# A change to a kernel

A Trainium2 kernel in raw Bass. Each change is traced through the code before it is run; then its result is given, and at the end why.

## The inputs

From the reference program:

~~~python
D_MODEL = 1024
BATCH = 1
SEQ = 256
DEPTH = 2
GRID_W = 64
CTX_LEN = 256
MIX_WIDTH = D_MODEL
N_BRANCH = 3
EPS = 1e-6
ROPE_THETA = 10000.0
SSD_HEAD_DIM = 64
SSD_HEADS = MIX_WIDTH // SSD_HEAD_DIM
SSD_GROUPS = 4
SSD_HPG = SSD_HEADS // SSD_GROUPS
SSD_STATE = 128
SSD_CONV = 5
SSD_CHUNK = 128
SSD_CONV_DIM = MIX_WIDTH + 2 * SSD_GROUPS * SSD_STATE
SSD_PROJ = MIX_WIDTH + SSD_CONV_DIM + 2 * SSD_HEADS
RWKV_HEAD_DIM = 64
RWKV_HEADS = MIX_WIDTH // RWKV_HEAD_DIM
RWKV_DECAY_LORA = 64
RWKV_AAA_LORA = 64
RWKV_GATE_LORA = 128
RWKV_GN_EPS = 64e-5
RWKV_PROJ = 3 * MIX_WIDTH + RWKV_DECAY_LORA + RWKV_AAA_LORA + RWKV_GATE_LORA
RWKV_SPLITS = [MIX_WIDTH, 2 * MIX_WIDTH, 3 * MIX_WIDTH, 3 * MIX_WIDTH + RWKV_DECAY_LORA, 3 * MIX_WIDTH + RWKV_DECAY_LORA + RWKV_AAA_LORA]
NA_HEAD_DIM = 64
NA_HEADS = MIX_WIDTH // NA_HEAD_DIM
NA_ROWS = 8
NA_COLS = 16
NA_QBLK = 16
NA_PROJ = 3 * MIX_WIDTH
GATE_PROJ = N_BRANCH * D_MODEL
MOE_GROUPS = 4
MOE_EXPERTS_PER_GROUP = 4
~~~

The reference program's inputs, by name, type and shape:

~~~text
x: float32 [1, 256, 1024]
c: float32 [1, 1024]
ctx: float32 [1, 256, 1024]
c_ctx: float32 [1024]
w_mod: float32 [2, 1024, 6144]
b_mod: float32 [2, 6144]
norm1_w: float32 [2, 1024]
norm2_w: float32 [2, 1024]
w_in: float32 [2, 1024, 12576]
ssd_conv_w: float32 [2, 5, 2048]
ssd_conv_b: float32 [2, 2048]
ssd_dt_bias: float32 [2, 2, 16]
ssd_a_log: float32 [2, 2, 16]
ssd_d: float32 [2, 16]
ssd_norm_w: float32 [2, 1024]
rwkv_mu: float32 [2, 3328]
rwkv_w0: float32 [2, 2, 1024]
rwkv_w2: float32 [2, 2, 64, 1024]
rwkv_a0: float32 [2, 2, 1024]
rwkv_a2: float32 [2, 2, 64, 1024]
rwkv_g2: float32 [2, 128, 1024]
rwkv_k_k: float32 [2, 1024]
rwkv_k_a: float32 [2, 1024]
rwkv_r_k: float32 [2, 16, 64]
rwkv_ln_w: float32 [2, 1024]
rwkv_ln_b: float32 [2, 1024]
na_rpb: float32 [2, 16, 15, 31]
w_branch: float32 [2, 3, 1024, 1024]
w_out: float32 [2, 1024, 1024]
moe_w_group: float32 [2, 1024, 4]
moe_b_group: float32 [2, 4]
moe_w_expert: float32 [2, 1024, 16]
moe_b_expert: float32 [2, 16]
moe_w_gate: float32 [2, 16, 1024, 768]
moe_w_up: float32 [2, 16, 1024, 768]
moe_w_down: float32 [2, 16, 768, 1024]
final_norm_w: float32 [1024]
~~~

## The kernel

This version passes the check below. Parts that the changes do not touch are left out, as marked.

~~~python
from collections import namedtuple
from contextlib import ExitStack, contextmanager
import numpy as np
import concourse.bass as bass
from concourse import mybir
F32 = mybir.dt.float32
ALU = mybir.AluOpType
ACT = mybir.ActivationFunctionType
AX = mybir.AxisListType
P = 128
D = 1024
KT = D // P
LC = 256
TT = 512
NT = TT // P
# ... lines 16 to 19 left out
GROUPS = 4
# ... lines 21 to 77 left out
    before = (j[:, None] < j[None]).astype(np.float32)
# ... lines 79 to 102 left out
    def __init__(self, eng, sem, turn=0, per=0, before=0):
        self.eng, self.sem, self.base, self.per, self.n = eng, sem, turn * per if per else 0, per, before
        self.before = before
# ... lines 106 to 133 left out
def const(k, name):
    at, n = CONSTS[name]
    return k.const[:, at:at + n]
# ... lines 137 to 139 left out
def inverse_root(k, act, rinv, sums, done):
    k.nc.scalar.activation(rinv, sums, ACT.Ln, scale=1.0 / D, bias=const(k, "eps")).then_inc(done, 1)
# ... lines 142 to 196 left out
def modulation(k):
    nc, l = k.nc, k.layer
    with ExitStack() as st:
        s = st.enter_context(phase(nc, "slab0 slab1 slab2 slab3 rows_part rows_done rows_in turned rows_free padded silu_c small rest vec "
                               "tokens square summed mean normed affine"))
        sc = st.enter_context(nc.sbuf_tensor(f"silu_c{l}", [P, KT, 32], F32))
# ... lines 203 to 233 left out
        def _(act):
# ... lines 235 to 243 left out
            nc.scalar.activation(sc[:, :, 0:2], k.cvec[:], ACT.Silu).then_inc(s.silu_c, 1)
            squares(act)
            for j in range(4):
# ... lines 247 to 249 left out
                nc.scalar.activation(rows[:, j % 2], k.bank[1 + j], ACT.Copy).then_inc(s.rows_in, 1)
# ... lines 251 to 259 left out
        def _(pe):
            def turn(j):
                pe.wait_ge(s.rows_in, j + 1)
                for q in range(4):
                    mm = nc.tensor.matmul(pm[:, 4 * j + q], rows[:, j % 2, P * q:P * q + P], const(k, "modsel"), start=True, stop=True)
                mm.then_inc(s.rows_free, 1)
            pe.wait_ge(s.silu_c, 1)
            for n in range(4):
# ... lines 268 to 275 left out
                if n == 1:
                    pe.wait_ge(s.summed, KT - 1)
                    nc.tensor.matmul(sums, const(k, "ones"), k.ssq[:], start=True, stop=True).then_inc(s.mean, 1)
# ... lines 279 to 284 left out
            pe.sem_inc(s.turned, 1)
        @block.vector
        def _(v):
            nc.vector.memset(sc[:], 0.0).then_inc(s.padded, 1)
# ... lines 289 to 298 left out
            v.wait_ge(s.turned, 1)
# ... lines 300 to 312 left out
def experts_dense(k, st, s, l, flag, t0):
# ... lines 314 to 325 left out
    def weights(sp):
        left_over = sp.value_load(flag[0:1, 0:1], min_val=0, max_val=1)
        with sp.If(left_over > 0):
            with sp.Fori(0, EXPERTS) as e:
                for f in range(HT):
# ... lines 331 to 333 left out
                    if f == 0:
                        sp.wait_ge(s.w_free, e + 1)
                        sp.dma_start(wb[:, t0:], k.d.comb[bass.ds(e, 1), t0:].to_broadcast([P, n])).then_inc(s.w0, 16)
# ... lines 337 to 395 left out
def norm_first(k, flag):
    nc, l = k.nc, k.layer
    with ExitStack() as st:
# ... lines 399 to 421 left out
        def _(pe):
            products(pe)
            for m in range(KT):
                pe.wait_ge(s.square, m + 1)
                nc.tensor.matmul(sums, const(k, "ones"), sq[:, m % 3], start=m == 0, stop=m == KT - 1).then_inc(s.summed, 1)
# ... lines 427 to 442 left out
class ModAhead:
    RING = 4
    def __init__(self, k, layer, blocks, ring, sums, turned, part, silu, selector):
        self.k, self.layer, self.first, self.n, self.ring, self.silu, self.selector = k, layer, blocks[0], len(blocks), ring, silu, selector
        self.acc, self.turned, self.tiles = sums, turned, KT * len(blocks)
        self.part = part.rearrange("p (c b n) -> p c b n", c=2, b=self.n)
        self.wv = k.d.w_mod[layer].rearrange("(kt p) c -> p kt c", p=P)
    def ask(self, sp, i, loaded, free):
        b, kt = i // KT, i % KT
        if i >= self.RING:
            sp.wait_ge(free, i - self.RING + 1)
        sp.dma_start(self.ring[:, i % self.RING], self.wv[:, kt, 1024 * (self.first + b):1024 * (self.first + b) + 1024]).then_inc(loaded[i % self.RING], 16)
    def add(self, v, do, i, loaded, free):
        nc, b, kt = self.k.nc, i // KT, i % KT
        v.wait_ge(loaded[i % self.RING], 16 * (i // self.RING + 1))
        tile = self.ring[:, i % self.RING]
        for c in range(2):
            by = self.silu[:, kt, c:c + 1]
            if kt == 0:
                do.put(nc.vector.tensor_scalar(self.acc[c], tile, by, None, ALU.mult))
            else:
                do.put(nc.vector.scalar_tensor_tensor(self.acc[c], tile, by, self.acc[c], ALU.mult, ALU.add))
        do.settle()
        v.sem_inc(free, 1)
        if kt == KT - 1:
            for c in range(2):
                do.do(nc.vector.transpose(self.turned, self.acc[c]))
                do.do(nc.vector.tensor_reduce(self.part[:, c, b], self.turned.rearrange("p (n q) -> p n q", q=32), AX.X, ALU.add))
    def sums(self, bank):
        nc = self.k.nc
        for j in range(4):
            parts = self.part.rearrange("p c b (m j) -> p j (c b m)", j=4)[:, j]
            mm = nc.tensor.matmul(bank[32 * j:32 * j + 32, 0:16 * self.n], self.selector, parts, start=True, stop=True)
        return mm
    def finish(self, do, bank, mod):
        k, nc = self.k, self.k.nc
        cols, n, m0 = k.cols[:, self.layer], 8 * self.n, 8 * self.first
        at = COLS["b_mod"][0] + m0
        for c in range(2):
            do.do(nc.vector.tensor_tensor(mod[:, m0:m0 + n, c], bank[:, n * c:n * c + n], cols[:, at:at + n], ALU.add))
        for which, (name, first) in enumerate((("norm1", 8), ("norm2", 32))):
            if first >= m0:
                for c in range(2):
                    w = cols[:, COLS[name][0]:COLS[name][0] + 8]
                    do.do(nc.vector.scalar_tensor_tensor(k.nscale[:, which, :, c], mod[:, first:first + 8, c], 1.0, w, ALU.add, ALU.mult))
# ... lines 488 to 525 left out
def ssd_mix(k, xbc, wdt, par, y, t0):
    nc, l = k.nc, k.layer
    tiles = [t for t in range(NT) if P * t >= t0]
    units = [(g, t) for g in range(GROUPS) for t in tiles]
    NU, per = len(units), len(tiles)
    chain = [[(d, ORDER[d][c]) for d in range(2)] for c in range(3)]
    slot_of = [{ORDER[d][c + 1]: c for c in range(3)} for d in range(2)]
    with ExitStack() as st:
        s = st.enter_context(phase(nc, "logits act vec summed grown xturned xtok swapped sines cosines roped bturned btok masked rates segments powers products reads "
                                       "keyed weighted state0 state1 spread shares passed scaled added diagonal skipped " + STREAM + " padded taps taps_free"))
        def sb(name, *shape):
            return st.enter_context(nc.sbuf_tensor(f"{name}{l}", [P, *shape], F32))
# ... lines 538 to 552 left out
        ident, up, low, ones = (const(k, n) for n in ("ident", "up", "low", "ones"))
        INC, REST, TOTAL = range(3)
        A, OFF, S, Y, CB = k.bank[0:2], k.bank[2], (k.bank[6], k.bank[3]), k.bank[4:6], k.bank[7]
# ... lines 556 to 563 left out
        def _(sp):
            w = k.d.w_in[l].rearrange("(kt p) c -> p kt c", p=P)
            sp.dma_start(wdt[:], w[:, :, C_DT:C_DT + 32]).then_inc(k.dt_in, 16)
            sp.dma_start(par[:], k.d.dt_par[l:l + 1].to_broadcast([P, 64])).then_inc(k.dt_in, 16)
# ... lines 568 to 574 left out
        def _(pe):
            mm, turn = nc.tensor.matmul, nc.tensor.transpose
            def states(g):
                pe.wait_ge(s.btok, g + 1)
                for c in range(3):
                    n = 3 * g + c
                    pe.wait_ge(s.keyed, n + 1)
                    if n >= 2:
                        pe.wait_ge(s.spread, n - 1)
# ... lines 584 to 586 left out
            def segments(u):
                g, t = units[u]
                pe.wait_ge(s.masked, u + 1)
# ... lines 590 to 599 left out
            def passed(u):
                g, t = units[u]
                pe.wait_ge(s.spread, 3 * g + 3)
# ... lines 603 to 608 left out
            def diagonal(u):
                pe.wait_ge(s.weighted, u + 1)
                pe.wait_ge(s.shares, u + 1)
                pe.wait_ge(s.added, u + 1)
# ... lines 613 to 643 left out
            def swapped(j):
# ... lines 645 to 648 left out
                mm(k.bank[4 + j % 2][:, 0:LC], const(k, "rope_perm"), xbc[:, 8 + f, LC:], start=True, stop=True).then_inc(s.swapped, 1)
# ... lines 650 to 711 left out
        def _(act):
# ... lines 713 to 719 left out
            def first_state(g):
                n = 3 * g
                act.wait_ge((s.state0, s.state1)[n % 2], n // 2 + 1)
                if g:
                    act.wait_ge(s.spread, n)
                if g >= 2:
                    act.wait_ge(s.passed, per * (g - 1))
                ac(H[:, g % 2, :, 0], S[n % 2].rearrange("p (d c) -> p d c", d=2), ACT.Copy).then_inc(s.spread, 1)
            def convolved(n):
# ... lines 729 to 731 left out
                ac(raw[:, n % 2, :, 2:2 + LC], three(k.bank[n % 4], 2), ACT.Copy).then_inc(s.padded, 1)
# ... lines 733 to 735 left out
            def take_x(j):
                half, t = j // 4, j % 4
                act.wait_ge(s.xturned, j + 1)
                ac(xtok[:, t, 512 * half:512 * half + 512], k.bank[(4 if half else 6) + j % 2], ACT.Copy).then_inc(s.xtok, 1)
            def take_b(g):
                act.wait_ge(s.bturned, g + 1)
                ac(btok[g].rearrange("p t n -> p (t n)"), k.bank[6 + g % 2], ACT.Copy).then_inc(s.btok, 1)
# ... lines 743 to 779 left out
        def _(pool):
            tt = nc.gpsimd.tensor_tensor
            def cosines(j):
# ... lines 783 to 785 left out
                tt(cosu[:, j % 2], xbc[:, 8 + pairs[j], LC:], const(k, "cos"), ALU.mult).then_inc(s.cosines, 1)
            def masked(u):
# ... lines 788 to 790 left out
                tt(mk[:, u % 2], tri.unsqueeze(2).to_broadcast([P, 2, 4, P]), da[:, :, t, heads(g)].unsqueeze(3).to_broadcast([P, 2, 4, P]), ALU.mult).then_inc(s.masked, 1)
            def shares(u):
# ... lines 793 to 795 left out
                tt(xd[:, u % 3], xtok[:, t, 256 * g:256 * g + 256].rearrange("p (o h c) -> p o h c", o=1, h=4).to_broadcast([P, 2, 4, 64]),
                   dt[:, :, t, heads(g)].unsqueeze(3).to_broadcast([P, 2, 4, 64]), ALU.mult).then_inc(s.shares, 1)
# ... lines 798 to 804 left out
            for u in range(NU):
                pool.wait_ge(s.xtok, 4 if units[u][0] < 2 else 8)
# ... lines 807 to 810 left out
        def _(v):
# ... lines 812 to 826 left out
            def spread(g):
                for c in range(1, 3):
                    n = 3 * g + c
                    v.wait_ge((s.state0, s.state1)[n % 2], n // 2 + 1)
                    v.wait_ge(s.spread, n)
# ... lines 832 to 836 left out
                    tt(H[:, g % 2, :, c], H[:, g % 2, :, c], S[n % 2].rearrange("p (d c) -> p d c", d=2), ALU.add).then_inc(s.spread, 1)
            def reads(u):
# ... lines 839 to 841 left out
                tt(cbm[:, u % 2], CB[:, 0:P].unsqueeze(1).to_broadcast([P, 2, P]), tri, ALU.mult).then_inc(s.reads, 1)
            def weighted(u):
# ... lines 844 to 847 left out
                tt(W[:, u % 3], E[:, u % 2].unsqueeze(1).to_broadcast([P, 2, 4, P]), cbm[:, u % 2].unsqueeze(2).to_broadcast([P, 2, 4, P]), ALU.mult)\
                    .then_inc(s.weighted, 1)
            def scaled(u):
                g, t = units[u]
                v.wait_ge(s.passed, u + 1)
                off = OFF.rearrange("p (d h c) -> p d h c", d=2, h=4)
                grow = ex[:, INC, :, t, heads(g)].unsqueeze(3).to_broadcast([P, 2, 4, 64])
                both = [d for d in range(2) if t in slot_of[d]]
                if len(both) == 2:
                    if u:
                        v.wait_ge(s.added, u)
# ... lines 859 to 864 left out
            def added(u):
                g, t = units[u]
                v.wait_ge(s.scaled, u + 1)
                if all(t in slot_of[d] for d in range(2)):
# ... lines 869 to 871 left out
                    tt(yo[:, u % 2], flat[:, 0], flat[:, 1], ALU.add).then_inc(s.added, 1)
                else:
                    v.sem_inc(s.added, 1)
            def skipped(u):
                g, t = units[u]
                v.wait_ge(s.diagonal, u + 1)
                for f in range(2):
                    x = slice(P * t, P * t + P)
                    ins = stt(y[:, 2 * g + f, x], xbc[:, 2 * g + f, x], col(k, "ssd_d", 2 * g + f), Y[u % 2][:, P * f:P * f + P], ALU.mult, ALU.add)
                ins.then_inc(s.skipped, 1)
            def bias_steps():
                v.wait_ge(s.logits, 1)
                v.wait_ge(k.dt_in, 32 * (l + 1))
                do.do(tt(lg[:], k.bank[6][:, 0:128].rearrange("p (t d h) -> p d t h", t=NT, d=2),
                         par[:, 0:32].rearrange("p (d o h) -> p d o h", d=2, o=1).to_broadcast([P, 2, NT, 16]), ALU.add))
            def decays():
# ... lines 888 to 890 left out
                do.do(tt(da[:], dt[:], par[:, 32:64].rearrange("p (d o h) -> p d o h", d=2, o=1).to_broadcast([P, 2, NT, 16]), ALU.mult))
# ... lines 892 to 900 left out
            def sines(j):
# ... lines 902 to 904 left out
                tt(rot[:, j % 2], k.bank[4 + j % 2][:, 0:LC], const(k, "sin"), ALU.mult).then_inc(s.sines, 1)
# ... lines 906 to 927 left out
            spread(0)
            reads(0)
            for u in range(NU + 1):
                if u < NU:
                    g = units[u][0]
# ... lines 933 to 935 left out
                    if u + 1 < NU:
# ... lines 937 to 940 left out
                if u < NU:
                    added(u)
                    if u % per == 1 and g + 1 < GROUPS:
                        spread(g + 1)
# ... lines 945 to 948 left out
                r = 2 * q + rr
                src = k.d.na_bias[k.layer, 2 * f + h, 3 - r:7 - r].rearrange("i c k -> c i k")
                yield bias[64 * rr:64 * rr + 64, f % 2, 2 * h + q, LC:].rearrange("p (r c) -> p r c", r=4), src
def branch_streams(k, t0):
    nc, l, y = k.nc, k.layer, k.br
    n = TT - t0
    order = [q for q in (2, 0, 3, 1) if q >= t0 // P]
    units = [(f, q) for f in range(KT) for q in order]
    NU = len(units)
    last_unit = {f: max(u for u in range(NU) if units[u][0] == f) for f in range(KT)}
# ... lines 959 to 978 stand in the diff
        w, wb = k.d.w_in[l].rearrange("(kt p) c -> p kt c", p=P), k.d.w_branch[l].rearrange("b (kt p) c -> p b kt c", p=P)
        loaded = (s.loaded0, s.loaded1)
        first = (t0, 0)
        sums = k.bank[4][:, 0:n]
        S, T, Y = k.bank[0:4], k.bank[4:6], k.bank[6:8]
        gates, projs = {0: k.bank[4:6], 2: k.bank[0:2]}, {0: k.bank[6:8], 2: k.bank[2:4]}
        gate_done, proj_done = {0: s.gate_done, 2: s.gate2_done}, {0: s.proj_done, 2: s.proj2_done}
        sig_done, merged = {0: s.sig_done, 2: s.sig2_done}, {0: s.merged, 2: s.merged2}
        def keys(q):
            return TT if q >= 2 else LC
        @block.sync
        def _(sp):
# ... lines 991 to 996 left out
            def ask_bias(f):
                for to, src in bias_rows(k, bias, f):
                    sp.dma_start(to, src).then_inc((s.bias0, s.bias1)[f % 2], 16)
            take_first_slabs(k, sp, loaded, 16)
            if l == 0:
                sp.dma_start(selector[:], k.d.selector).then_inc(s.selector, 16)
# ... lines 1003 to 1008 left out
            sp.wait_ge(s.cleared, 1)
# ... lines 1010 to 1020 left out
            for f in range(2, KT):
                sp.wait_ge(s.scored, 2 * last_unit[f - 2] + 2)
# ... lines 1023 to 1032 left out
        def _(pool):
            if l == 0:
                for i in range(ahead.RING):
                    ahead.ask(pool, i, mod_in, s.mod_free)
            nc.gpsimd.memset(bias[:], 0.0).then_inc(s.cleared, 1)
            if l == 0:
                for i in range(ahead.RING, ahead.tiles):
                    ahead.ask(pool, i, mod_in, s.mod_free)
            mask = const(k, "namask").rearrange("p (o c) -> p o c", o=1).to_broadcast([P, 4, 256])
            for f in range(KT):
                pool.wait_ge((s.bias0, s.bias1)[f % 2], 128 * (f // 2 + 1))
                dst = bias[:, f % 2, :, LC:]
                nc.gpsimd.tensor_tensor(dst, dst, mask, ALU.add).then_inc(s.added, 1)
                pool.wait_ge(s.added, f + 1)
                nc.gpsimd.tensor_scalar(dst, dst, 8.0, None, ALU.mult).then_inc(s.masked, 1)
            if l == 0:
                pool.wait_ge(s.weighed, 2 * NU)
# ... lines 1050 to 1055 left out
        def _(pe):
# ... lines 1057 to 1069 left out
            def queries_and_keys():
                for j in range(16):
# ... lines 1072 to 1076 left out
                    if j == 1:
                        pe.wait_ge(s.summed, KT - 1)
                        nc.tensor.matmul(sums, const(k, "ones"), ssq[:, t0:], start=True, stop=True).then_inc(s.sum, 1)
# ... lines 1080 to 1093 left out
            def proj(b, t):
                h, j = t // 2 % 2, t % 2
                if t >= 2:
                    pe.wait_ge(merged[b], t - 1)
                tile(projs[b][j][:, 0:n], lambda kt: merge_slab(k, h)[:, 1, kt, P * j:P * j + P], lambda kt: y[:, kt, t0:], proj_done[b])
            def scores(u):
                f, q = units[u]
                if u >= 2:
                    pe.wait_ge(s.scored, 2 * u - 2)
                for h in range(2):
                    hs = slice(64 * h, 64 * h + 64)
                    nc.tensor.matmul(S[2 * (u % 2) + h][:, 0:keys(q)], qk[hs, f, P * q:P * q + P], qk[hs, 8 + f, 0:keys(q)],
                                     start=True, stop=True).then_inc(s.scores, 1)
            def turn(j):
                _, q = units[j // 2]
                pe.wait_ge(s.exped, j + 1)
                if j >= 2:
                    pe.wait_ge(s.turned_out, j - 1)
# ... lines 1112 to 1133 stand in the diff
            pe.wait_ge(s.v_out, 8)
            gate(0, 0)
            gate(0, 1)
            pe.wait_ge(s.scaled, KT)
            for t in range(KT):
                if t == KT - 1:
                    scores(0)
                proj(0, t)
                if t + 2 < KT:
                    gate(0, t + 2)
                if l == 0 and t == 2:
                    pe.wait_ge(s.mod_sum, 1)
                    pe.wait_ge(s.selector, 16)
                    ahead.sums(k.bank[3]).then_inc(s.mod_sum, 1)
                if l == 0 and t == KT - 2:
                    pe.wait_ge(s.mod_done, 1)
            pe.wait_ge(s.sig_done, KT)
            for u in range(NU):
# ... lines 1152 to 1168 stand in the diff
                    gate(2, t + 2)
                if t == KT - 2:
                    pe.wait_ge(s.loaded0, 208)
                    for j in range(2):
                        tile(T[j], slab(0, j), lambda kt: k.h[:, kt], s.low_done)
        @block.scalar
        def _(act):
            ac = nc.scalar.activation
            def square(j):
                act.wait_ge(s.multiplied, j + 1)
# ... lines 1179 to 1190 left out
            def queries_and_keys():
                for j in range(16):
                    act.wait_ge(s.qk_done, j + 1)
                    ac(qk[:, j, first[j // 8]:], k.bank[j % 4][:, first[j // 8]:], ACT.Copy).then_inc(s.qk_out, 1)
# ... lines 1195 to 1197 left out
            def values():
                for j in range(8):
                    act.wait_ge(s.v_done, j + 1)
                    ac(vtok[:, j % 4, 512 * (j // 4):512 * (j // 4) + 512], k.bank[j], ACT.Copy).then_inc(s.v_out, 1)
            def sigmoid(b, t):
                act.wait_ge(gate_done[b], t + 1)
                if t >= 2:
                    act.wait_ge(merged[b], t - 1)
                ac(sg[:, t % 2, t0:], gates[b][t % 2][:, 0:n], ACT.Sigmoid).then_inc(sig_done[b], 1)
            def powers(j):
                _, q = units[j // 2]
                act.wait_ge(s.scored, j + 1)
                ac(sc[:, j % 4, 0:keys(q)], sc[:, j % 4, 0:keys(q)], ACT.Exp, scale=-1.0, bias=mx[:, j % 4, 0:1],
                   accum_out=mx[:, j % 4, 1:2]).then_inc(s.exped, 1)
# ... lines 1212 to 1220 stand in the diff
                    act.wait_ge(s.low_done, j + 1)
                    ac(raw[:, j, :, 1:1 + LC], three(T[j], 2), ACT.Copy).then_inc(s.low_raw, 1)
            if l == 0:
                ac(silu[:], k.cvec[:], ACT.Silu).then_inc(s.silu_c, 1)
            gate_z()
            queries_and_keys()
            if l == 0:
                act.wait_ge(s.mod_free, ahead.tiles)
            values()
            act.wait_ge(s.multiplied, KT)
# ... lines 1231 to 1234 left out
            for j in range(2 * NU):
                turned(j)
                if j + 2 < 2 * NU:
                    powers(j + 2)
            act.wait_ge(s.merged, KT)
# ... lines 1240 to 1246 left out
        def _(v):
# ... lines 1248 to 1254 left out
            def gate_and_norm():
                for j in range(KT):
# ... lines 1257 to 1260 left out
                    if l == 0 and j:
                        ahead.add(v, mod, j - 1, mod_in, s.mod_free)
# ... lines 1263 to 1266 left out
            def first_merge(t):
                v.wait_ge(s.sig_done, t + 1)
                v.wait_ge(s.proj_done, t + 1)
                tt(k.acc[:, t, t0:], sg[:, t % 2, t0:], projs[0][t % 2][:, 0:n], ALU.mult).then_inc(s.merged, 1)
# ... lines 1271 to 1277 left out
            def score(j):
                u, h = j // 2, j % 2
                f, q = units[u]
                v.wait_ge(s.scores, j + 1)
                v.wait_ge(s.masked, f + 1)
                add = bias[:, f % 2, 2 * h + q - 2] if q >= 2 else bias[:, 0, 0, 0:LC]
                if j >= 4:
                    v.wait_ge(s.turned, j - 3)
                    v.wait_ge(s.recip, j - 3)
                nc.vector.tensor_tensor_reduce(sc[:, j % 4, 0:keys(q)], S[2 * (u % 2) + h][:, 0:keys(q)], add, -0.125, 3.0e38, ALU.add, ALU.min,
                                               mx[:, j % 4, 0:1]).then_inc(s.scored, 1)
# ... lines 1289 to 1313 stand in the diff
            if l == 0:
                for i in range(KT - 1, ahead.tiles):
                    ahead.add(v, mod, i, mod_in, s.mod_free)
                v.sem_inc(s.mod_sum, 1)
            for t in range(KT - 1):
                first_merge(t)
                if l == 0 and t == 3:
                    v.wait_ge(s.mod_sum, 2)
                    ahead.finish(mod, k.bank[3], k.mod)
                    v.sem_inc(s.mod_done, 1)
            score(0)
            score(1)
            first_merge(KT - 1)
            for u in range(NU):
                if u + 1 < NU:
                    score(2 * u + 2)
                    score(2 * u + 3)
# ... lines 1331 to 1339 stand in the diff
            for t in range(KT - 1):
                second_merge(t)
            for j in range(2):
                v.wait_ge(s.low_done, 2)
                v.wait_ge(s.low_raw, j + 1)
                token_shift(nc, do, raw[:, j], three(low[:, j], 2), col(k, ("mu_wa", "mu_g")[j]))
            second_merge(KT - 1)
def rwkv_parts(k):
    place = [k.ring[:, h].rearrange("p kt c -> p (kt c)") for h in range(2)]
    parts, at = State(), 0
    parts.w3 = place[0][:, 0:3 * D].rearrange("p (j kt c) -> p j kt c", j=3, kt=KT)
    parts.low = place[0][:, 3 * D:3 * D + 2 * TT].rearrange("p (j t) -> p j t", j=2)
    sizes = (6 * (LC + 2), 2 * TT, TT, TT, 2 * P, P)
# ... lines 1353 to 1402 left out
def rwkv_heads(k, y, t0):
    nc, l = k.nc, k.layer
    n = TT - t0
    TURNS = KT
    NC = 8
# ... lines 1408 to 1411 left out
    with ExitStack() as st:
        s = st.enter_context(phase(nc, "w_in0 w_in1 w_in2 second_in dec low_in low_free passed proj rawin derived pcd mid shifted kfd wa wa_in gate gate_in kksq kkn "
                                       "normin invn sig less cen inner grown exps dsum feat rdec bonus_in bonus_d bvd bvr rpd "
                                       "tmade tok gdone nevac gevac masked xhalf xready plus oready prod0 prod1 ev_a ev_v g1 g1in p2 p2a p2v g3 g3in "
                                       "rdone rin ch0 ch1 st0 st1 y_done ysum mean_d yc sq var_d vlog root va vb "
                                       "loaded0 loaded1 gate_done proj_done sig_done product merged"))
        def sb(name, *shape):
            return st.enter_context(nc.sbuf_tensor(f"{name}{l}", [P, *shape], F32))
        parts = rwkv_parts(k)
        w3, lora, g2, raw, ld, kk, tmp, low = parts.w3, parts.lora, parts.g2, parts.raw, parts.ld, parts.kk, parts.tmp, parts.low
        rkv, cc, bb, ks = sb("rkv", 3, TT), sb("cc", 2, 2, TT), sb("bb", 2, 2, TT), sb("ks", TT)
        bv, yb = sb("bv", TT), sb("yb", TT)
        pall, pc, ln = sb("pall", KT, N_RCOL + 7), sb("pc", N_RCOL + 7), sb("ln", 2)
        half, em, gg, fixed = sb("half", 2, NC), sb("em", 2, NC), sb("gg", 2, NC), sb("fixed", 2)
        gm = sb("gm", 2, 4, NC, 64)
        second_w3 = gm[:].rearrange("p h j c t -> p (h j c t)")[:, 0:3 * D].rearrange("p (j kt c) -> p j kt c", j=3, kt=KT)
        inv = [sb(f"inv{h}", 7, NC, 64) for h in range(2)]
        bkt, ag, vt = sb("bkt", 2, 2, NC, 64), sb("ag", 2, NC, 2, 64), sb("vt", 2, NC, 64)
        rp = sb("rp", 2, NC, 64)
# ... lines 1431 to 1438 left out
        spread = lambda ap, m=NC: one(ap).to_broadcast([P, m, 64])
        eye64 = const(k, "eye64")
# ... lines 1441 to 1449 left out
        def mask(name, swapped):
            return const(k, name)[:, 64 * swapped:64 * swapped + 64]
# ... lines 1452 to 1488 left out
        def _(pe):
# ... lines 1490 to 1507 left out
            def gate_and_norm(c):
# ... lines 1509 to 1513 left out
                mm(k.bank[NORM_BANK], const(k, "headones"), tmp, start=True, stop=True).then_inc(s.kkn, 1)
# ... lines 1515 to 1547 left out
            def bonus(b, ended):
# ... lines 1549 to 1551 left out
                mm(k.bank[BONUS_BANK], const(k, "headones"), ks[:], start=True, stop=True).then_inc(s.bonus_d, 1)
# ... lines 1553 to 1689 left out
            def mean(b):
                pe.wait_ge(s.ysum, b(1, 1))
                mm(k.bank[SUM_BANK][:, 0:n], const(k, "headones"), yb[:, t0:], start=True, stop=True).then_inc(s.mean_d, 1)
            def variance(b):
                pe.wait_ge(s.sq, b(1, 1))
                mm(k.bank[SUM_BANK][:, 0:n], const(k, "headones"), yq[:, t0:], start=True, stop=True).then_inc(s.var_d, 1)
# ... lines 1696 to 1755 left out
            def proj(t):
                h, j = t // 2 % 2, t % 2
                if t >= 2:
                    pe.wait_ge(s.merged, t - 1)
# ... lines 1760 to 1798 left out
        def _(act):
            ac = nc.scalar.activation
            def keep(j, c, nth, banks=RAW_BANK):
                act.wait_ge(s.proj, nth)
                act.wait_ge(s.shifted, c(3, (3, 1, 2)[j]))
                ac(raw[:, j, segs if j == 0 else slice(0, 2), 1:1 + LC],
                   k.bank[banks[j]][:, WHOLE[j]:].rearrange("p (a c) -> p a c", c=LC), ACT.Copy).then_inc(s.rawin, 1)
# ... lines 1806 to 1816 left out
            def gate(c, at):
                act.wait_ge(s.gate, c(1, 1))
                ac(y[:, at, t0:], one(k.bank[GATE_BANK][:, 0:n]), ACT.Copy).then_inc(s.gate_in, 1)
# ... lines 1820 to 1835 left out
            def tokens(b):
                for j in range(2):
                    act.wait_ge(s.tmade, b(16, 4 * j + 4))
                    for h in range(2):
                        ac(bkt[:, h, j], eight(k.bank[KEY_BANKS[j][h]]), ACT.Copy).then_inc(s.tok, 1)
                act.wait_ge(s.tmade, b(16, 12))
                for h in range(2):
                    ac(ag[:, h, :, 0], eight(k.bank[LEFT_BANKS[h]]), ACT.Copy).then_inc(s.tok, 1)
                act.wait_ge(s.tmade, b(16, 16))
                for h in range(2):
                    ac(vt[:, h], eight(k.bank[V_BANKS[h]]), ACT.Copy).then_inc(s.tok, 1)
# ... lines 1847 to 1849 left out
            def gram(b, j, done, chunks):
                act.wait_ge(s.gdone, b(22, done))
                for h in range(2):
                    ac(gm[:, h, j, chunks], eight(k.bank[GRAM_BANKS[j][h]])[:, chunks], ACT.Copy).then_inc(s.gevac, 1)
            def inverse(b, g):
                for h, nth, into, how, bank in EVACUATIONS[g]:
                    if how == "copy":
                        act.wait_ge((s.prod0, s.prod1)[h], b(2 * N_PROD, 2 * nth))
                        ac(slot(h, into), eight(k.bank[bank]), ACT.Copy).then_inc(s.ev_a, 1)
            def gram_times_v(b):
                act.wait_ge(s.g1, b(4, 4))
                for h in range(2):
                    ac(ag[:, h, :, 1], eight(k.bank[GTV_BANKS[h]]), ACT.Copy).then_inc(s.g1in, 1)
            def apply_inverse(b):
                act.wait_ge(s.p2, b(8, 4))
                for h in range(2):
                    ac(wu[h][:, 0:4], three(k.bank[P2_BANKS[h][0]], 4), ACT.Copy).then_inc(s.p2a, 1)
            def y_out(b):
                act.wait_ge(s.y_done, b(2, 4))
                ac(yb[:, t0:], k.bank[Y_BANK][:, t0:], ACT.Copy).then_inc(s.ysum, 1)
# ... lines 1870 to 1918 left out
            def first_keep(j):
                act.wait_ge(s.proj, j + 1)
                ac(raw[:, j, segs if j == 0 else slice(0, 2), 1:1 + LC],
                   k.bank[FIRST_BANK[j]][:, WHOLE[j]:].rearrange("p (a c) -> p a c", c=LC), ACT.Copy).then_inc(s.rawin, 1)
# ... lines 1923 to 1944 left out
            for t in range(KT):
                act.wait_ge(s.gate_done, t + 1)
                if t >= 2:
                    act.wait_ge(s.merged, t - 1)
                ac(sg[:, t % 2, t0:], gates[t % 2][:, 0:n], ACT.Sigmoid).then_inc(s.sig_done, 1)
        @block.gpsimd
        def _(pool):
# ... lines 1952 to 1967 left out
            def off_diagonal(h, name):
                tt(slot(h, "o"), gm[:, h, 0], spread(const(k, name)), ALU.mult).then_inc(s.oready, 1)
            def with_mask(b, h, j, nth, name):
                chunks = slice(0, NC) if j == 2 else slice(first_out, NC)
                pool.wait_ge(s.gevac, b(6, nth))
                tt(gm[:, h, j, chunks], gm[:, h, j, chunks], spread(mask(name, h), chunks.stop - chunks.start), ALU.mult).then_inc(s.masked, 1)
            def masks(b, ended):
                pool.wait_ge(s.nevac, b(6, 1))
                tt(slot(0, "XT"), slot(0, "n1"), spread(eye64), ALU.add).then_inc(s.xready, 1)
                pool.wait_ge(s.nevac, b(6, 4))
                tt(slot(1, "XT"), gm[:, 1, 0], spread(const(k, "bd16")), ALU.mult).then_inc(s.xhalf, 1)
                pool.wait_ge(s.xhalf, b(1, 1))
                tt(slot(1, "XT"), slot(1, "XT"), spread(eye64), ALU.add).then_inc(s.xready, 1)
                pool.wait_ge(s.ev_v, b(N_EV_V, 1))
                tt(slot(1, "X"), slot(1, "q0"), spread(eye64), ALU.add).then_inc(s.plus, 1)
# ... lines 1983 to 1988 left out
                tt(slot(1, "q1"), slot(1, "n0"), spread(eye64), ALU.add).then_inc(s.plus, 1)
# ... lines 1990 to 2014 left out
        def _(v):
# ... lines 2016 to 2073 left out
            def taken(b, done, into, bank, by):
                v.wait_ge(s.gdone, b(22, done))
                tt(into, eight(k.bank[bank]), spread(by), ALU.mult).then_inc(s.nevac, 1)
# ... lines 2077 to 2085 left out
            def inverse(b, g):
                for h, nth, into, how, bank in EVACUATIONS[g]:
# ... lines 2088 to 2095 left out
                    else:
                        tt(dst, src, spread(eye64), ALU.add).then_inc(s.ev_v, 1)
# ... lines 2098 to 2101 left out
            def chunk_moves(b):
                v.wait_ge(s.g3, b(8, 4))
                for z in range(2):
                    tt(mt[z], eight(k.bank[M_BANKS[z]]), spread(eye64), ALU.add).then_inc(s.g3in, 1)
            def chunk_sums(b):
                v.wait_ge(s.g3, b(8, 8))
                for z in range(2):
                    tt(nw[z], eight(k.bank[N_BANKS[z]]), gg[:, z].unsqueeze(2).to_broadcast([P, NC, 64]), ALU.mult).then_inc(s.g3in, 1)
# ... lines 2110 to 2204 left out
            def finish(m, b, at):
                out(m, b, at)
                m.end()
# ... lines 2208 to 2256 left out
            for t in range(KT):
# ... lines 2258 to 2262 left out
                tt(k.acc[:, t, t0:], k.acc[:, t, t0:], a, ALU.add).then_inc(s.merged, 1)
FRONT = "sum root scaled moved shifted logits vec act over_in ranked indexed last list_turned flagged listed tokens tok_in stored"
def expert_front(k, rt, ws, slots, t0, tok, st, s, on_positions):
# ... lines 2266 to 2272 left out
    one = st.enter_context(nc.sbuf_tensor(f"r1{l}", [P, 8, nt, 1], F32))
    over = st.enter_context(nc.sbuf_tensor(f"ro{l}", [P, nt, 16], F32))
    last = st.enter_context(nc.sbuf_tensor(f"rl{l}", [P, 4], F32))
# ... lines 2276 to 2282 left out
    halves = [(n, half) for n in range(nt) for half in range(2)]
# ... lines 2284 to 2290 left out
    def products(pe):
        nc.tensor.matmul(k.bank[0][:, 0:n_tok], const(k, "ones"), k.ssq[:, t0:], start=True, stop=True).then_inc(s.sum, 1)
# ... lines 2293 to 2306 left out
                mm = nc.tensor.transpose(k.bank[1 + j % 4][:, P * f:P * f + P], k.h[:, 4 * half + f, t0 + P * n:t0 + P * n + P], const(k, "ident"))
# ... lines 2308 to 2314 left out
    def lists(pe):
        pe.wait_ge(s.last, 1)
        for n in range(nt):
            nc.tensor.transpose(k.bank[5][0:16, P * n:P * n + P], over[:, n], const(k, "ident"))
        nc.tensor.transpose(k.bank[6][0:1, P:2 * P], last[:, 0:1], const(k, "ident")).then_inc(s.list_turned, 1)
    def norm_and_turns(act):
# ... lines 2321 to 2330 left out
        for j, (n, half) in enumerate(halves):
# ... lines 2332 to 2335 left out
            nc.scalar.activation(tok[:, n, 512 * half:512 * half + 512], k.bank[1 + j % 4], ACT.Copy).then_inc(s.tok_in, 1)
    def norm_and_seats(v):
# ... lines 2338 to 2350 left out
        tt, B4 = nc.vector.tensor_tensor, [P, nt, 4]
# ... lines 2352 to 2417 left out
        tt(over[:], over[:], comb, ALU.mult).then_inc(s.last, 1)
# ... lines 2419 to 2487 left out
def experts(k, rt, tok, ws, t0):
# ... lines 2489 to 2491 left out
    C = P // E
    with ExitStack() as st:
        s = st.enter_context(phase(nc, FRONT + " cleared onehot gathered gath_in sturned s_in silu hid hid_turned hid_in out_done ys_in sc_done acc_in"))
        def sb(name, *shape):
            return st.enter_context(nc.sbuf_tensor(f"{name}{l}", [P, *shape], F32))
# ... lines 2497 to 2520 left out
        def _(pool):
            nc.gpsimd.memset(k.acc[:, :, t0:], 0.0).then_inc(s.cleared, 1)
# ... lines 2523 to 2575 left out
        def _(pe):
            mm, turn, ident = nc.tensor.matmul, nc.tensor.transpose, const(k, "ident")
# ... lines 2578 to 2646 left out
def experts_rows(k, rt, tok, ws):
    nc, l = k.nc, k.layer
    R, C, q = EXPERTS, SLOTS, k.pool_dma
    with ExitStack() as st:
        s = st.enter_context(phase(nc, FRONT + " onehot turned xs_in silu hid ys_in weighed mixed back acc_in mod0 mod1 mod2 mod3 mod_free mod_vec mod_sum mod_done silu_c selector"))
        def sb(name, *shape):
            return st.enter_context(nc.sbuf_tensor(f"{name}{l}", [P, *shape], F32))
        row, xs, hid, ys = sb("xrow", 3, D), sb("xs", KT, C), sb("hid", 2, HT, C), sb("ys", 2, D)
        silu, selector, oh = sb("next_silu", KT, 2), sb("next_selector", 32), sb("oh", NT, C)
# ... lines 2656 to 2665 left out
        ahead = ModAhead(k, l + 1, range(6), k.acc[:].rearrange("p (a b) c -> p a (b c)", a=4), (tok[:, 0], tok[:, 1]), tok[:, 2], tok[:, 3, 0:384], silu, selector[:])
# ... lines 2667 to 2786 left out
        def _(pe):
            mm, turn, ident = nc.tensor.matmul, nc.tensor.transpose, const(k, "ident")
# ... lines 2789 to 2803 left out
            def gate_and_up(r):
                if r:
                    pe.wait_ge(s.hid, r)
                for kt in range(KT):
# ... lines 2808 to 2812 left out
                    for j in range(2 * HT):
                        m = mm(wide[j // 4][:, C * (j % 4):C * (j % 4) + C], w[:, P * j:P * j + P], xs[:, kt], start=kt == 0 and j % 4 == 0, stop=kt == KT - 1,
                               skip_group_check=True)
# ... lines 2816 to 2851 left out
def finish(k, flag):
    nc = k.nc
    with ExitStack() as st:
        s = st.enter_context(phase(nc, DENSE + " updated square summed root scaled stored"))
        sq = st.enter_context(nc.sbuf_tensor("sq_final", [P, 3, LC], F32))
        rinv = st.enter_context(nc.sbuf_tensor("rinv_final", [P, LC], F32))
        weights, products, silus, dense_sums = experts_dense(k, st, s, DEPTH - 1, flag, LC)
        block = st.enter_context(nc.Block())
        out = k.d.out.rearrange("(kt p) t -> p kt t", p=P)
        sums = k.bank[0][:, 0:LC]
        @block.sync
        def _(sp):
            weights(sp)
            for m in range(0, KT, 2):
                sp.wait_ge(s.scaled, m + 2)
                sp.dma_start(out[:, m:m + 2], k.h[:, m:m + 2, LC:]).then_inc(s.stored, 16)
            sp.wait_ge(s.stored, 16 * (KT // 2))
        @block.scalar
        def _(act):
            silus(act)
            for m in range(KT):
                act.wait_ge(s.updated, m + 1)
                if m >= 3:
                    act.wait_ge(s.summed, m - 2)
                nc.scalar.activation(sq[:, m % 3], k.x[:, m, LC:], ACT.Square).then_inc(s.square, 1)
            act.wait_ge(s.summed, KT)
            inverse_root(k, act, rinv[:], sums, s.root)
        @block.tensor
        def _(pe):
            products(pe)
            for m in range(KT):
                pe.wait_ge(s.square, m + 1)
                nc.tensor.matmul(sums, const(k, "ones"), sq[:, m % 3], start=m == 0, stop=m == KT - 1).then_inc(s.summed, 1)
        @block.vector
        def _(v):
            dense_sums(v)
            for m in range(KT):
                nc.vector.scalar_tensor_tensor(k.x[:, m, LC:], k.acc[:, m, LC:], k.mod[:, 40 + m, 1:2], k.x[:, m, LC:], ALU.mult, ALU.add).then_inc(s.updated, 1)
            v.wait_ge(s.root, 2)
            for m in range(KT):
                nc.vector.scalar_tensor_tensor(k.h[:, m, LC:], k.x[:, m, LC:], k.final[:, m:m + 1], rinv[:], ALU.mult, ALU.mult).then_inc(s.scaled, 1)
class State:
    pass
def program(nc, d):
    _cleared.clear()
    with ExitStack() as st:
        def sb(name, shape):
            return st.enter_context(nc.sbuf_tensor("sb_" + name, shape, F32))
# ... lines 2900 to 2906 left out
        k.bank = [st.enter_context(nc.psum_tensor(f"bank{i}", [P, 512], F32))[:] for i in range(8)]
        k.x, k.h, k.acc, k.br = (sb(n, [P, KT, TT]) for n in ("x", "h", "acc", "branch"))
        k.ring = sb("ring", [P, 2, KT, 512])
        k.const, k.cols, k.rcols = sb("consts", [P, N_CONST]), sb("cols", [P, DEPTH, N_COL]), sb("rcols", [P, DEPTH, 8, N_RCOL])
        k.cvec, k.final = sb("cvec", [P, KT, 2]), sb("final", [P, KT])
        flag = st.enter_context(nc.sbuf_tensor("left_over", [1, 1], mybir.dt.int32))
# ... lines 2913 to 2998 left out
~~~

## The check

Each version is built for the chip and then run in the instruction-level simulator with its race detector on. The run must end, and the outputs must be finite and agree with the reference within bounds. A version can fail by a data race, a semaphore race, a deadlock, NaN or inf, wrong values, a read of memory that it has not written, or a refusal by the build. The simulator fills memory that was never written with NaN and refuses most reads of bytes that still belong to an earlier tile.

## Change 1, to the kernel above

~~~diff
--- before.py
+++ after.py
@@ -959,20 +959,21 @@
     with ExitStack() as st:
         s = st.enter_context(phase(nc, "loaded0 loaded1 z_done silu_done multiplied square summed sum root scaled qk_done qk_out v_done v_out "
                                        "gate_done proj_done sig_done merged gate2_done proj2_done sig2_done product2 merged2 "
-                                       "cleared bias0 bias1 added masked scores scored exped recip turned turned_out weighed ready ysaved yturned "
+                                       "cleared bias0 bias1 added masked scores scored exped recip turned turned_out weighed saved spread rates "
                                        "low_done low_raw low_vec low_act zero silu_c selector mod_free mod_vec mod_sum mod_done"))
         def sb(name, *shape):
             return st.enter_context(nc.sbuf_tensor(f"{name}{l}", [P, *shape], F32))
         qk, vtok, bias = sb("qk", 16, TT), sb("vtok", NT, D), sb("nabias", 2, 4, TT)
         zs, sq, ssq, rinv = sb("zs", 2, TT), sb("sq_gate", 2, TT), sb("ssq_gate", TT), sb("rinv_branch", TT)
-        sc, pt, ysb, mx = sb("sc", 4, TT), sb("pt", 3, NT, P), sb("ysb", 2, P), sb("mx", 4, 3)
+        sc, pt, part, mx = sb("sc", 4, TT), sb("pt", 4, NT, P), sb("part", 2, P), sb("mx", 4, 3)
         silu, selector = sb("first_silu", KT, 2), sb("first_selector", 32)
         block = st.enter_context(nc.Block())
         sg = zs
         halves = sc[:].rearrange("p (h a) c -> p h (a c)", h=2)
         mod_in = (k.pool_dma.mod0, k.pool_dma.mod1, k.pool_dma.mod2, k.pool_dma.mod3)
-        ahead = ModAhead(k, l, range(2, 6), vtok, (halves[:, 0], halves[:, 1]), pt[:].rearrange("p a b c -> p (a b c)")[:, 0:1024],
-                         ysb[:].rearrange("p a b -> p (a b)"), silu, selector[:])
+        spare = pt[:].rearrange("p a b c -> p (a b c)")
+        ahead = ModAhead(k, l, range(2, 6), vtok, (halves[:, 0], halves[:, 1]), spare[:, 0:1024],
+                         spare[:, 1024:1024 + 2 * P], silu, selector[:])
         raw = qk[:].rearrange("p a c -> p (a c)")[:, 0:4 * (LC + 2)].rearrange("p (j a c) -> p j a c", j=2, a=2)
         blank = vtok[:, 0]
         low, w3 = rwkv_parts(k).low, rwkv_parts(k).w3
@@ -1112,22 +1113,21 @@
                 for t in range(keys(q) // P):
                     mm = nc.tensor.transpose(T[j % 2][:, P * t:P * t + P], sc[:, j % 4, P * t:P * t + P], const(k, "ident"))
                 mm.then_inc(s.turned, 1)
-            def weigh(j):
-                u, h = j // 2, j % 2
+            def weigh(u):
                 f, q = units[u]
-                pe.wait_ge(s.turned_out, j + 1)
-                if h == 0:
-                    pe.wait_ge(*((s.yturned, u - 1) if u >= 2 else (s.merged, KT)))
-                for t in range(keys(q) // P):
-                    mm = nc.tensor.matmul(Y[u % 2][:, 64 * h:64 * h + 64], pt[:, j % 3, t], vtok[:, t, P * f + 64 * h:P * f + 64 * h + 64],
-                                          start=t == 0, stop=t == keys(q) // P - 1)
-                mm.then_inc(s.weighed, 1)
-                if h:
-                    turn_y(u)
-            def turn_y(u):
-                if u:
-                    pe.wait_ge(s.ysaved, 2 * u)
-                    nc.tensor.transpose(Y[u % 2][:, P:2 * P], ysb[:, (u - 1) % 2], const(k, "ident")).then_inc(s.ready, 1)
+                pe.wait_ge(*((s.saved, u - 1) if u >= 2 else (s.merged, KT)))
+                pe.wait_ge(s.recip, 2 * u + 2)
+                for h in range(2):
+                    nc.tensor.matmul(Y[u % 2][64 * h:64 * h + 64, P:2 * P], mx[:, (2 * u + h) % 4, 2:3].to_broadcast([P, 64]), const(k, "ident"),
+                                     start=True, stop=True).then_inc(s.spread, 1)
+                pe.wait_ge(s.turned_out, 2 * u + 2)
+                last = keys(q) // P - 1
+                for t in range(last + 1):
+                    for h in range(2):
+                        mm = nc.tensor.matmul(Y[u % 2][64 * h:64 * h + 64, 0:P], vtok[:, t, P * f + 64 * h:P * f + 64 * h + 64], pt[:, (2 * u + h) % 4, t],
+                                              start=t == 0, stop=t == last, skip_group_check=True)
+                        if t == last:
+                            mm.then_inc(s.weighed, 1)
             gate_z()
             queries_and_keys()
             values()
@@ -1152,17 +1152,14 @@
                 if u + 1 < NU:
                     scores(u + 1)
                 turn(2 * u)
+                turn(2 * u + 1)
                 if u:
-                    weigh(2 * u - 1)
-                turn(2 * u + 1)
-                weigh(2 * u)
-            weigh(2 * NU - 1)
+                    weigh(u - 1)
             pe.wait_ge(s.scored, 2 * NU)
             gate(2, 0)
-            pe.wait_ge(s.yturned, NU - 1)
-            turn_y(NU)
+            weigh(NU - 1)
             gate(2, 1)
-            pe.wait_ge(s.yturned, NU)
+            pe.wait_ge(s.saved, NU)
             for t in range(KT):
                 proj(2, t)
                 if t + 2 < KT:
@@ -1212,9 +1209,9 @@
             def turned(j):
                 _, q = units[j // 2]
                 act.wait_ge(s.turned, j + 1)
-                if j >= 3:
-                    act.wait_ge(s.weighed, j - 2)
-                ac(pt[:, j % 3].rearrange("p t c -> p (t c)")[:, 0:keys(q)], T[j % 2][:, 0:keys(q)], ACT.Copy).then_inc(s.turned_out, 1)
+                if j >= 4:
+                    act.wait_ge(s.weighed, 2 * (j // 2) - 2)
+                ac(pt[:, j % 4].rearrange("p t c -> p (t c)")[:, 0:keys(q)], T[j % 2][:, 0:keys(q)], ACT.Copy).then_inc(s.turned_out, 1)
             def low_inputs():
                 act.wait_ge(s.low_vec, 1)
                 for j in range(2):
@@ -1289,25 +1286,17 @@
             def inverse_sum(j):
                 v.wait_ge(s.exped, j + 1)
                 if j >= 4:
-                    v.wait_ge(s.ysaved, j - 3)
+                    v.wait_ge(s.spread, j - 3)
                 nc.vector.reciprocal(mx[:, j % 4, 2:3], mx[:, j % 4, 1:2]).then_inc(s.recip, 1)
-            def save(j):
-                u, h = j // 2, j % 2
+            def save(u):
+                f, q = units[u]
+                v.wait_ge(s.spread, 2 * u + 2)
                 v.wait_ge(s.weighed, 2 * u + 2)
-                if u:
-                    v.wait_ge(s.ready, u)
-                v.wait_ge(s.recip, j + 1)
-                nc.vector.tensor_scalar(ysb[:, u % 2, 64 * h:64 * h + 64], Y[u % 2][:, 64 * h:64 * h + 64], mx[:, j % 4, 2:3], None, ALU.mult)\
-                    .then_inc(s.ysaved, 1)
-            def save_turned(u):
-                f, q = units[u - 1]
-                v.wait_ge(s.ready, u)
-                nc.vector.tensor_copy(y[:, f, P * q:P * q + P], Y[u % 2][:, P:2 * P]).then_inc(s.yturned, 1)
-            def finish(u):
-                save(2 * u)
-                save(2 * u + 1)
-                if u:
-                    save_turned(u)
+                if u >= 2:
+                    v.wait_ge(s.saved, u - 1)
+                nc.vector.tensor_copy(part[:, u % 2], Y[u % 2][:, P:2 * P]).then_inc(s.rates, 1)
+                v.wait_ge(s.rates, u + 1)
+                tt(y[:, f, P * q:P * q + P], Y[u % 2][:, 0:P], part[:, u % 2], ALU.mult).then_inc(s.saved, 1)
             if l == 0:
                 v.wait_ge(s.silu_c, 1)
             gate_and_norm()
@@ -1331,9 +1320,8 @@
                 inverse_sum(2 * u)
                 inverse_sum(2 * u + 1)
                 if u:
-                    finish(u - 1)
-            finish(NU - 1)
-            save_turned(NU)
+                    save(u - 1)
+            save(NU - 1)
             do = Steps(v, s.low_vec)
             v.wait_ge(s.scores, 2 * NU)
             do.do(nc.vector.memset(raw, 0.0))
~~~

### Trace

1. The hunks, in order.
   - (a) Semaphores `ready ysaved yturned` become `saved spread rates`. `pt` grows from 3 to 4 slots, and `ysb` becomes `part` of the same shape. The scratch of `ModAhead` moves into `spare`, a flat view of `pt`.
   - (b) PE `weigh(j)` and `turn_y` become one `weigh(u)`. It makes two broadcast matmuls into `Y[u % 2][.., P:2 * P]` and value products into `[.., 0:P]`, on banks 6 and 7.
   - (c) The PE loop makes both turns, then `weigh(u - 1)`. The tail has one `weigh(NU - 1)` between the two gates.
   - (d) ACT `turned` uses `j % 4` and a new `weighed` count.
   - (e) DVE `inverse_sum` waits on `spread`, and `save`, `save_turned`, `finish` become one `save(u)`.
   - (f) The DVE loop and tail follow.

2. Space and views. `pt` is 4·4·128 = 2048 floats, 2048 bytes more per partition. The phase's printed tensors come to 32768+16384+16384+4096+4096+2048+2048+8192+8192+1024+48+64+128 = 95472 bytes. `rwkv_heads` lists 98304 bytes from `rkv`, `cc`, `bb`, `ks`, `bv`, `yb`, `gm`, `inv`, `bkt`, `ag`, `vt`, `rp` alone, before its smaller and hidden ones, and it also stands beside x, h, acc, br and ring. The growth is not the peak unless hidden lines nest other tensors around this phase.

3. `ModAhead` scratch. `self.part` is split with c=2, b=4, and each reduce writes 1024/32 = 32 values, so 2·4·32 = 256 floats are needed. `spare[:, 1024:1024 + 2 * P]` is 256 floats, ending at 1280 of 2048, disjoint from `spare[:, 0:1024]`. Can ACT's `pt[:, 2]` (floats 1024 to 1535) overwrite sums still to be read? PE reads them in `ahead.sums(k.bank[3])`, whose last matmul raises `mod_sum`. DVE then waits for 2 and raises `mod_done`, on which PE waits at t = KT-2, before any `turn`. ACT writes `pt` only after `s.turned`. Order holds.

4. The algebra of `weigh`. The broadcast matmul has lhsT `mx[..2:3]` broadcast to [128, 64] and rhs the identity, so row m, column n is the reciprocal of query n. Value product: lhsT is `vtok` [keys, 64 channels], rhs is `pt[:, slot, t]` [keys, 128 queries], giving [channel, query] on partitions 64h to 64h+63. Their product is the channel-major block that `y[:, f, P * q:P * q + P]` wants, with no second transpose. Normalising after the sum is linear, so values agree. All 128 partitions of `mx[..2:3]` are written by `reciprocal`, and the 0·x terms of the identity product stay finite because the sums of exponentials are finite and positive.

5. PSUM bits. Are two open groups in one bank harmful? With h=0 and h=1 interleaved over t, h=0 covers quadrants 0 and 1 and h=1 covers 2 and 3. The Trainium skill's PSUM page says `first_mm` clears only the quadrants the matmul writes and that groups in different quadrants are independent. At t=0 the clear takes the bits of the broadcast columns too, but not their data, and nothing accumulates on them later. `skip_group_check=True` is set on the value products, as it is in `gate_and_up`. Both column tiles use K=128, so no pair of row tiles meets in a bank. No partial sum is lost.

6. Y reuse. Bank 6 is written at u=0 after `(s.merged, KT)`, so `projs[0]` has been read; u=1 uses the same wait for bank 7. At u=2 the wait is `saved >= 1`, which is `save(0)` finished; at the last unit it is NU-2, which is `save(NU-3)`, the same bank. DVE reads bank u%2 only after `spread` and `weighed` both reach 2u+2, so PE has finished there. DVE and PE do not share the bank.

7. `pt` reuse. At j=4 ACT waits `weighed >= 2`, unit 0 complete, and slot 0 held j=0. At j=5 it is 2 again, slot 1, unit 0. At j=2NU-1 it is 2NU-4, unit NU-3, slot owner j-4. `weighed` rises once per h at t == last, two per unit. PE matmuls complete in program order, so the count names the unit. PE reads after `turned_out >= 2u+2`, and for q < 2 only t = 0 and 1, which ACT wrote.

8. `mx` column 2. `inverse_sum(j)` overwrites what broadcast j-4 reads. `spread >= j-3` is exactly its completion: j=4 needs 1, j=5 needs 2. PE reads after `recip >= 2u+2`. Column 1 is rewritten by ACT for j only after `score(j)`, which waits `recip >= j-3`; that chain remains. The removed `recip` wait of `save` is replaced through `spread`.

9. DVE neighbours. `tensor_copy` into `part` is followed by `v.wait_ge(s.rates, u + 1)`, so the read of `part` sees completed data. Rewriting `part[:, u % 2]` waits `saved >= u-1`, which is `save(u-2)`. The multiply has one PSUM input and one SBUF input, which is legal. Does writing `y` meet reads by `proj(0, t)`? `save(0)` needs `spread >= 2`, which follows `merged >= KT`, after all those products.

10. Deadlock, by hand.
   - PE trip 0: `scores(1)`, `turn(0)`, `turn(1)`. DVE trip 0: scores 2 and 3, then the two reciprocals.
   - PE trip 1: `scores(2)` needs `scored >= 2`, met; turns 2 and 3 need `exped` 3 and 4, which ACT makes after `turned(0)` and `turned(1)`; `weigh(0)` needs `recip >= 2`, met.
   - DVE trip 1 scores 4 and 5 (`turned >= 1, 2`), makes reciprocals 2 and 3, then `save(0)`.
   - DVE trip 2: `inverse_sum(4)` needs `spread >= 1` from `weigh(0)`, already in PE trip 1.
   - In general trip u of DVE needs `weigh(u - 2)` from PE trip u-1, and `weigh(u - 1)` needs `saved >= u-2` from DVE trip u-2. ACT `turned(2u+1)` needs `weighed >= 2u-2`, `weigh(u - 2)`, also earlier.
   - The tail: `weigh(NU - 1)` needs `save(NU - 3)`, both turned tiles and reciprocals, none behind gate 2.

   There is no cycle.

11. The tail. `gate(2, 0)` writes bank 0 after `scored >= 2 * NU`, so S is read. `proj(2, t)` reads `y` after `saved >= NU`, counting `save(NU - 1)`. The low products into T follow `turned_out >= 2 * NU` inside `weigh(NU - 1)`. The pool's wait for `weighed >= 2 * NU` still means every `vtok` read is over, and its maximum is unchanged.

12. What stays hidden. Lines 1023-1032, 1050-1055 and 1240-1246 could mention a removed semaphore name; they are not shown and are not counted. The stationary operand with a step of 0 is not forbidden here: the PSUM and TensorE pages give no limit that excludes it, and dim 0 still steps one partition.

13. Weighing. No step left a fault standing. The riskiest new access is the interleaved pair of accumulation groups beside the broadcast in one bank, closed by the disjoint `64 * h:64 * h + 64` outputs and the `saved` wait. The forecast is that the version passes, with residual risk in a hidden reference or a builder check on the broadcast weights.

Verdict before the run: it passes the check (chance of passing: 85 in 100).

### Result

The version passed the check. It also gave the right result on a Trainium2 chip.

## Why change 1 passed

A near version failed with a data race:

~~~text
PsumBankConflict: PSUM bank conflict (core 0): DVE READ(bank6) and the earlier PE WRITE(bank6) both use PSUM bank 6, partitions 0-31, and nothing orders them: the earlier instruction is PE instruction #942 and engine DVE is only synchronized with PE instructions through #935.
Prior Instruction I-2513 :  PE Matmult out=[dt.float32@bank6_set:[[512, 64], [1, 128]]] in=[dt.float32@pt0_set+384:[[2048, 128], [1, 128]], dt.float32@vtok0_set+3072:[[4096, 128], [1, 64]]] start_tensor_calc=False stop_tensor_calc=True tile_size=(128, 64) tile_position=(0, 0)  update:S[weighed_3]++1
[cut]
~~~

From that version to this one:

~~~diff
--- before.py
+++ after.py
@@ -1292,9 +1292,9 @@
                 f, q = units[u]
                 v.wait_ge(s.spread, 2 * u + 2)
+                v.wait_ge(s.weighed, 2 * u + 2)
                 if u >= 2:
                     v.wait_ge(s.saved, u - 1)
                 nc.vector.tensor_copy(part[:, u % 2], Y[u % 2][:, P:2 * P]).then_inc(s.rates, 1)
                 v.wait_ge(s.rates, u + 1)
-                v.wait_ge(s.weighed, 2 * u + 2)
                 tt(y[:, f, P * q:P * q + P], Y[u % 2][:, 0:P], part[:, u % 2], ALU.mult).then_inc(s.saved, 1)
             if l == 0:
~~~

The easiest place to break is `save(u)`: DVE reads columns `P:2 * P` of `Y[u % 2]` while PE still has value products to write into columns `0:P` of the same bank. The columns are disjoint, but the Trainium skill's PSUM page makes bank × quadrant the unit: two engines must not access one bank and quadrant at once, disjoint columns included. `v.wait_ge(s.spread, 2 * u + 2)` covers only the two broadcasts, which `weigh` issues first. `v.wait_ge(s.weighed, 2 * u + 2)`, standing before `tensor_copy`, makes DVE wait until both last products are complete.

The near version put that wait after `s.rates`, just before `tt`. Its message names a `bank6` conflict, partitions 0-31, with PE #942, and DVE synchronized only through #935. The printed matmul has `stop_tensor_calc=True`, `pt0_set+384` (slot 0, t = 3) and `vtok0_set+3072`, so it is the last h = 0 product of unit 0, or of unit 2 if `t0` is 0, which has the same slot, bank and offsets. If #935 is the second broadcast, #942 is the seventh product, which matches t = 3, h = 0. The DVE read is likely `tensor_copy`, which the message does not name.

In the other direction, `(s.saved, u - 1)` holds PE back before it rewrites the bank.

The trace in hindsight. The forecast was right. Step 6 decided it: DVE reads the bank only after `spread` and `weighed` both reach 2u+2. Step 13 ranked another access as riskiest, the interleaved groups, closed by the `64 * h` outputs and the `saved` wait; it left out the `weighed` line that the near run shows to be vital.

Step 10's general line omits that DVE trip u also needs `weigh(u - 1)`, made in PE trip u, for `save(u - 1)`; the order still has no cycle. The result settles step 12's doubts over removed names in left-out lines and the broadcast stationary operand, and step 2's open space question. Those rested on unseen lines or on a missing rule.

To carry over. When a change puts two results with separate semaphores into one PSUM bank, check that a reader on another engine waits for every PE write to that bank and quadrant that PE is not itself holding back until the read is done, not only for the columns it reads.
